# A change to a kernel

A Trainium2 kernel in Tile for eight cores. Each change is traced through the code before it is run; then its result is given, and at the end why.

## The reference

~~~python
import jax, jax.numpy as jnp
from jax import lax
import numpy as np
D_MODEL = 1024
BATCH = 1
SEQ = 1024
DEPTH = 1
HGRN_WIDTH = D_MODEL
HGRN_HEADS = 8
HGRN_EXPAND = HGRN_WIDTH // HGRN_HEADS
HGRN_HEAD_V = HGRN_WIDTH // HGRN_HEADS
HGRN_FDIM = HGRN_HEADS * HGRN_EXPAND
GLA_HEADS = 4
GLA_KEY = D_MODEL // 2
GLA_VAL = D_MODEL
GLA_HEAD_K = GLA_KEY // GLA_HEADS
GLA_HEAD_V = GLA_VAL // GLA_HEADS
GLA_GATE_RANK = 16
GLA_GATE_TAU = 16.0
N_BRANCH = 2
CHUNK = 64
EPS = 1e-6
F_FLOOR = 1e-20
IN_SPLITS = (HGRN_FDIM, HGRN_FDIM, HGRN_WIDTH, HGRN_WIDTH,
             GLA_KEY, GLA_KEY, GLA_VAL, GLA_VAL,
             GLA_GATE_RANK,
             N_BRANCH * D_MODEL)
D_IN = sum(IN_SPLITS)
IN_OFFSETS = tuple(int(v) for v in np.cumsum(IN_SPLITS)[:-1])
kernel_name = "hybrid_hgrn2_gla_adaln"
def rms_norm(x, w):
    xf = x.astype(jnp.float32)
    y = xf * lax.rsqrt(jnp.mean(xf * xf, axis=-1, keepdims=True) + EPS)
    return (y * w.astype(jnp.float32)).astype(x.dtype)
def chunked_gated_linear_attention(q, k, v, log_a, scale):
    B, T, H, K = q.shape
    V = v.shape[-1]
    n = T // CHUNK
    f32 = jnp.float32
    def to_chunks(t):
        return t.astype(f32).reshape(B, n, CHUNK, H, t.shape[-1]).transpose(1, 0, 3, 2, 4)
    qc, kc, vc, gc = to_chunks(q * scale), to_chunks(k), to_chunks(v), to_chunks(log_a)
    causal = jnp.tril(jnp.ones((CHUNK, CHUNK), dtype=bool))[:, :, None]
    def step(S, inp):
        qi, ki, vi, gi = inp
        b = jnp.cumsum(gi, axis=2)
        o_inter = jnp.einsum('bhck,bhkv->bhcv', qi * jnp.exp(b), S)
        diff = b[:, :, :, None, :] - b[:, :, None, :, :]
        decay = jnp.where(causal, jnp.exp(jnp.minimum(diff, 0.0)), 0.0)
        scores = jnp.einsum('bhtk,bhsk,bhtsk->bhts', qi, ki, decay)
        o_intra = jnp.einsum('bhts,bhsv->bhtv', scores, vi)
        b_last = b[:, :, -1:, :]
        S_new = S * jnp.exp(b_last[:, :, 0, :])[..., None] + jnp.einsum(
            'bhsk,bhsv->bhkv', ki * jnp.exp(b_last - b), vi)
        return S_new, o_inter + o_intra
    S0 = jnp.zeros((B, H, K, V), f32)
    _, o = lax.scan(step, S0, (qc, kc, vc, gc))
    return o.transpose(1, 0, 3, 2, 4).reshape(B, T, H, V).astype(v.dtype)
def hgrn2_branch(hq, hf, hi, hz, lb, norm_w):
    B, T, _ = hq.shape
    q = jax.nn.silu(hq).reshape(B, T, HGRN_HEADS, HGRN_EXPAND)
    fr = hf.astype(jnp.float32).reshape(B, T, HGRN_HEADS, HGRN_EXPAND)
    lb = jnp.clip(lb.astype(jnp.float32), 0.0, 1.0).reshape(HGRN_HEADS, HGRN_EXPAND)
    f = lb + (1.0 - lb) * jax.nn.sigmoid(fr)
    log_f = jnp.log(jnp.maximum(f, F_FLOOR))
    k = (1.0 - lb) * jax.nn.sigmoid(-fr)
    v = hi.reshape(B, T, HGRN_HEADS, HGRN_HEAD_V)
    o = chunked_gated_linear_attention(q, k, v, log_f, 1.0)
    o = rms_norm(o.reshape(B, T, HGRN_WIDTH), norm_w)
    return o * jax.nn.silu(hz)
def gla_branch(gq, gk, gv, gz, ga, alpha_w, alpha_b, norm_w):
    B, T, _ = gq.shape
    q = gq.reshape(B, T, GLA_HEADS, GLA_HEAD_K)
    k = gk.reshape(B, T, GLA_HEADS, GLA_HEAD_K)
    v = gv.reshape(B, T, GLA_HEADS, GLA_HEAD_V)
    log_a = jax.nn.log_sigmoid((ga @ alpha_w + alpha_b).astype(jnp.float32)) / GLA_GATE_TAU
    log_a = log_a.reshape(B, T, GLA_HEADS, GLA_HEAD_K)
    o = chunked_gated_linear_attention(q, k, v, log_a, GLA_HEAD_K ** -0.5)
    o = rms_norm(o, norm_w)
    return o.reshape(B, T, GLA_VAL) * jax.nn.silu(gz)
def setup_float32(seed: int = 0) -> dict:
    key = jax.random.key(0)
    ks = jax.random.split(key, 16)
    f32 = jnp.float32
    nrm = lambda k, shape, s: jax.random.normal(k, shape, f32) * s
    return {
        "x": nrm(ks[0], (BATCH, SEQ, D_MODEL), 1.0),
        "c": nrm(ks[1], (BATCH, D_MODEL), 1.0),
        "ada_w": nrm(ks[2], (DEPTH, D_MODEL, 3 * D_MODEL), 0.5 * D_MODEL ** -0.5),
        "ada_b": nrm(ks[3], (DEPTH, 3 * D_MODEL), 0.01),
        "norm_w": 1.0 + nrm(ks[4], (DEPTH, D_MODEL), 0.02),
        "w_in": nrm(ks[5], (DEPTH, D_MODEL, D_IN), D_MODEL ** -0.5),
        "hgrn_lb_logits": nrm(ks[6], (DEPTH, HGRN_FDIM), 0.5),
        "hgrn_norm_w": 1.0 + nrm(ks[7], (DEPTH, HGRN_WIDTH), 0.02),
        "gla_alpha_w": nrm(ks[8], (DEPTH, GLA_GATE_RANK, GLA_KEY), GLA_GATE_RANK ** -0.5),
        "gla_alpha_b": nrm(ks[9], (DEPTH, GLA_KEY), 0.1),
        "gla_norm_w": 1.0 + nrm(ks[10], (DEPTH, GLA_HEAD_V), 0.02),
        "w_branch": nrm(ks[11], (DEPTH, N_BRANCH, HGRN_WIDTH, D_MODEL), HGRN_WIDTH ** -0.5),
        "w_out": nrm(ks[12], (DEPTH, D_MODEL, D_MODEL), D_MODEL ** -0.5),
        "final_norm_w": 1.0 + nrm(ks[13], (D_MODEL,), 0.02),
    }
def reference_float32(x, c, ada_w, ada_b, norm_w, w_in, hgrn_lb_logits, hgrn_norm_w, gla_alpha_w,
              gla_alpha_b, gla_norm_w, w_branch, w_out, final_norm_w):
    B, T, _ = x.shape
    c_act = jax.nn.silu(c)
    p = jax.nn.softmax(hgrn_lb_logits.astype(jnp.float32), axis=0)
    lb_all = jnp.cumsum(p, axis=0) - p[0:1]
    for l in range(DEPTH):
        mod = c_act @ ada_w[l] + ada_b[l]
        shift, scale, gate = jnp.split(mod, 3, axis=-1)
        h = rms_norm(x, norm_w[l]) * (1.0 + scale[:, None, :]) + shift[:, None, :]
        proj = h @ w_in[l]
        hq, hf, hi, hz, gq, gk, gv, gz, ga, mg = jnp.split(proj, IN_OFFSETS, axis=-1)
        y_h = hgrn2_branch(hq, hf, hi, hz, lb_all[l], hgrn_norm_w[l])
        y_g = gla_branch(gq, gk, gv, gz, ga, gla_alpha_w[l], gla_alpha_b[l], gla_norm_w[l])
        u_h = y_h @ w_branch[l, 0]
        u_g = y_g @ w_branch[l, 1]
        mg = jax.nn.sigmoid(mg.reshape(B, T, N_BRANCH, D_MODEL))
        merged = mg[:, :, 0] * u_h + mg[:, :, 1] * u_g
        x = x + gate[:, None, :] * (merged @ w_out[l])
    return rms_norm(x, final_norm_w)
_drawn_inputs = setup_float32
def setup_float32(seed=0):
    import zlib
    import numpy as np
    out = dict(_drawn_inputs(seed))
    spreads = {}
    factors = {'ada_b': 8.0,
     'norm_w': 8.0,
     'hgrn_norm_w': 8.0,
     'gla_alpha_b': 8.0,
     'gla_norm_w': 8.0,
     'final_norm_w': 2.741}
    for name, (base, spread) in spreads.items():
        noise = np.random.default_rng([zlib.crc32(name.encode()), seed]).standard_normal(out[name].shape)
        drawn = base * np.exp(spread * noise) if base else spread * noise
        out[name] = __import__('jax').numpy.asarray(drawn.astype(out[name].dtype))
    for name, factor in factors.items():
        out[name] = (out[name] * factor).astype(out[name].dtype)
    return out
def setup_inputs():
    return {k: jnp.asarray(v).astype(jnp.bfloat16) for k, v in setup_float32(0).items()}
def reference(**inputs):
    out = reference_float32(**{k: v.astype(jnp.float32) for k, v in inputs.items()})
    return jax.tree.map(lambda v: v.astype(jnp.bfloat16), out)
~~~

## The kernel

This version passes the check below. Parts that the changes do not touch are left out, as marked.

~~~python
import numpy as np
import ml_dtypes
import concourse.bass as bass
from concourse import mybir
A = mybir.AluOpType
F = mybir.ActivationFunctionType
BF = mybir.dt.bfloat16
F32 = mybir.dt.float32
U16 = mybir.dt.uint16
I32 = mybir.dt.int32
EPS = 1e-6
F_FLOOR = 1e-20
# ... lines 13 to 32 left out
def kernel(tc, ins, outs):
# ... lines 34 to 41 left out
    for n in MASKED:
        m = (s // (2 * n) == t // (2 * n)) & (s % (2 * n) < n) & (t % (2 * n) >= n)
        masks.append(np.broadcast_to(m[:, None, :], (128, 4, 32)))
# ... lines 45 to 49 left out
    ident_d = nc.inline_tensor(ident_np, name="c_ident")
    masks_d = nc.inline_tensor(masks_np, name="c_masks")
    dmask_d = nc.inline_tensor(dmask_np, name="c_dmask")
    pair_d = nc.inline_tensor(pair_np, name="c_pair")
    with (
        tc.manual_schedule(engines={mybir.EngineType.SP}),
        tc.sbuf_pool(name="c", bufs=1) as cp,
        tc.sbuf_pool(name="w", bufs=2) as wp,
        tc.sbuf_pool(name="ov", bufs=1) as ovp,
        tc.psum_pool(name="mm", bufs=4) as mmp,
        tc.psum_pool(name="at", bufs=4) as atp,
    ):
        pid = nc.sync.partition_id()
        head = nc.sync.snap(pid >> 1)
        def ov(shape, name, kb):
            return ovp.tile(shape, BF, name=name, offset=kb * 1024)
        def after(dma, ins_, cls=mybir.DependencyClass.Sync):
            tc.add_manual_dep(
                dma.ins, ins_.ins.name, mybir.DependencyInfo(cls, mybir.DependencyReason.DATA), reason="order"
            )
        cvec = cp.tile([128, 8], BF, name="cvec")
        nc.sync.dma_start(out=cvec[:], in_=ins["c"][0].rearrange("(p k) -> p k", k=8))
        adab = cp.tile([128, 3], BF, name="adab")
        nc.gpsimd.dma_start(out=adab[:], in_=ins["ada_b"][0].rearrange("(j p) -> p j", p=128))
        ident = cp.tile([128, 128], BF, name="ident")
        nc.gpsimd.dma_start(out=ident[:], in_=ident_d[:])
        normw = cp.tile([128, 8], BF, name="normw")
        nc.gpsimd.dma_start(out=normw[:], in_=ins["norm_w"][0].rearrange("(k p) -> p k", p=128))
        alpha_b = cp.tile([128, 1], BF, name="alpha_b")
        nc.gpsimd.dma_start(out=alpha_b[:], in_=ins["gla_alpha_b"][0].rearrange("(p o) -> p o", o=1))
        hnw = cp.tile([128, 1], BF, name="hnw")
        nc.gpsimd.dma_start(out=hnw[:], in_=ins["hgrn_norm_w"][0].rearrange("(p o) -> p o", o=1))
        gnw = cp.tile([128, 1], BF, name="gnw")
        nc.gpsimd.dma_start(out=gnw[:], in_=ins["gla_norm_w"][0].rearrange("(p o) -> p o", o=1))
        w_in_v = w_in.rearrange("(k p) d -> p k d", p=128)
        xv = x.rearrange("(j p) d -> j p d", p=128)
        xt = []
        def load_x(j):
            xj = ov([128, 1024], f"x{j}", 16 + 2 * j)
            xt.append(xj)
            return nc.sync.dma_start(out=xj[:], in_=xv[j])
# ... lines 91 to 104 stand in the diff
        nc.vector.memset(w_ga[:], 0.0)
        alpha_w = cp.tile([128, 128], BF, name="alpha_w")
        nc.vector.memset(alpha_w[:], 0.0)
        mod = cp.tile([128, 8, 3], F32, name="mod")
        rcvs = {
            (br, h): cp.tile([128, 8, 2, 64], BF, name=f"rcv{br}{h}") for br in range(2) for h in range(2)
        }
        exch = tc.collective(
            replica_groups=GROUPS, shared_outs=[mod[:]] + [t[:] for t in rcvs.values()], sems=5
        )
        cc = exch.__enter__()
        csg = cp.tile([128, 8], F32, name="csg")
        nc.scalar.activation(csg[:], cvec[:], F.Sigmoid)
        csil = cp.tile([128, 8], BF, name="csil")
        nc.vector.tensor_tensor(out=csil[:], in0=csg[:], in1=cvec[:], op=A.mult)
        mps = mmp.tile([128, 512], F32, name="mps", tag="mm")
        for j in range(3):
            for k in range(8):
                nc.tensor.matmul(
                    mps[:, j : j + 1], lhsT=ada[:, k, 128 * j : 128 * j + 128], rhs=csil[:, k : k + 1],
                    start=(k == 0), stop=(k == 7),
                )
        mymod = cp.tile([128, 3], F32, name="mymod")
        mm_i = nc.vector.tensor_tensor(out=mymod[:], in0=mps[:, 0:3], in1=adab[:], op=A.add)
        inc = cc.remote_dma_broadcast_einops(mod[:], mymod[:], remote_sem=cc.sems[4], repeat="R p f -> S p R f")
        cc.wait_inc(cc.sems[4], inc, acquire=[mod[:]])
# ... lines 131 to 137 stand in the diff
            after(nc.gpsimd.dma_start(**kw), mm_i)
        for g in range(4):
            late_dma(out=alpha_w[32 * g : 32 * g + 16, :], in_=ins["gla_alpha_w"][0])
        masks_t = cp.tile([128, 5, 4, 32], U16, name="masks_t")
        late_dma(out=masks_t[:], in_=masks_d[:])
        dmask = cp.tile([128, 4, 32], BF, name="dmask")
        late_dma(out=dmask[:], in_=dmask_d[:])
        w_v = ov([128, 8, 256], "w_v", 4)
        nc.sync.dma_start(out=w_v[:, :, 0:128], in_=w_in_v[:, :, bass.ds(2048 + pid * 128, 128)])
        nc.sync.dma_start(out=w_v[:, :, 128:256], in_=w_in_v[:, :, bass.ds(5120 + pid * 128, 128)])
        w_gk, _ = load_w("gk", 4608 + head * 128, 8)
        w_gq, _ = load_w("gq", 4096 + head * 128, 10)
        w_hz, _ = load_w("hz", 3072 + pid * 128, 12)
        w_gz, _ = load_w("gz", 6144 + pid * 128, 14)
        pair = cp.tile([128, 128], F32, name="pair")
        late_dma(out=pair[:], in_=pair_d[:])
        fnw = cp.tile([128, 512], BF, name="fnw")
        fw = ins["final_norm_w"]
        for hh in range(2):
            late_dma(
                out=fnw[64 * hh : 64 * hh + 64, :],
                in_=fw[512 * hh : 512 * hh + 512].unsqueeze(0).to_broadcast([64, 512]),
            )
        wb = cp.tile([128, 2, 8, 1024], BF, name="wb")
        def load_wb(br):
            for k2 in range(4):
                nc.sync.dma_start(
                    out=wb[:, br, 2 * k2 : 2 * k2 + 2],
# ... lines 166 to 194 stand in the diff
        hT = cp.tile([128, 8, 1024], BF, name="hT")
        gsc = cp.tile([128, 8], F32, name="gsc")
        shf = cp.tile([128, 8], F32, name="shf")
        gatc = cp.tile([128, 8], BF, name="gatc")
        modv = mod[:].rearrange("p a b -> p (a b)")
        def norm(h):
            for jj in range(4):
                j = 4 * h + jj
                if jj % 2 == 0:
                    sq = ov([128, 1024], f"sqa{j}", 38)
                    nc.scalar.activation(sq[:], xt[j][:], F.Square, accum_out=ssx[:, j : j + 1])
                else:
                    sq = ov([128, 1024], f"sqd{j}", 40)
                    nc.vector.scalar_tensor_tensor(
                        out=sq[:], in0=xt[j][:], scalar=1.0, in1=xt[j][:], op0=A.mult, op1=A.mult,
                        accum_out=ssx[:, j : j + 1],
                    )
            sl = slice(4 * h, 4 * h + 4)
            rsqrt(rx[:, sl], ssx[:, sl], 4, 1.0 / 1024)
            for jj in range(4):
                j = 4 * h + jj
                nc.vector.tensor_scalar(
                    out=xt[j][:], in0=xt[j][:], scalar1=rx[:, j : j + 1], scalar2=None, op0=A.mult
                )
        def transp(h):
            for k2 in range(4):
                tp = atp.tile([128, 2, 512], BF, name="tp", tag="at")
                for kk in range(2):
                    k = 2 * k2 + kk
                    for jj in range(4):
                        nc.tensor.transpose(
                            tp[:, kk, 128 * jj : 128 * jj + 128], xt[4 * h + jj][:, 128 * k : 128 * k + 128], ident[:]
                        )
                for kk in range(2):
                    k = 2 * k2 + kk
                    dst = hT[:, k, 512 * h : 512 * h + 512]
                    if kk == 0:
                        nc.vector.tensor_scalar(
                            out=dst, in0=tp[:, kk], scalar1=gsc[:, k : k + 1], scalar2=shf[:, k : k + 1],
                            op0=A.mult, op1=A.add,
                        )
                    else:
                        nc.scalar.activation(
                            dst, tp[:, kk], F.Identity, scale=gsc[:, k : k + 1], bias=shf[:, k : k + 1]
                        )
        norm(0)
        nc.vector.scalar_tensor_tensor(out=gsc[:], in0=modv[:, 8:16], scalar=1.0, in1=normw[:], op0=A.add, op1=A.mult)
        nc.vector.tensor_copy(out=shf[:], in_=modv[:, 0:8])
        transp(0)
        def proj(wt, h):
            ps = mmp.tile([128, 512], F32, name="pj", tag="mm")
            for k in range(8):
                nc.tensor.matmul(
                    ps[:], lhsT=wt[:, k, :], rhs=hT[:, k, 512 * h : 512 * h + 512],
                    start=(k == 0), stop=(k == 7),
                )
            return ps
        def ct(ps):
            return ps[:].rearrange("p (c t) -> p c t", c=4)
        def tcv(ap):
            return ap.rearrange("p t c -> p c t")
        V = cp.tile([128, 8, 256], BF, name="V")
        def hgrn_in(h):
            tot = wp.tile([128, 256, 4], F32, name="toth", tag="tot", bufs=3)
            k1 = wp.tile([128, 128, 4], BF, name="k1h", tag="k1", bufs=3)
            ps = proj(w_hf, h)
            nc.scalar.activation(tcv(tot[:, 0:128, :]), ct(ps), F.Sigmoid)
            nc.scalar.activation(tcv(k1[:]), ct(ps), F.Sigmoid, scale=-1.0)
            nc.vector.tensor_scalar(
                out=tot[:, 0:128, :], in0=tot[:, 0:128, :], scalar1=F_FLOOR, scalar2=None, op0=A.max
            )
            ps = proj(w_hq, h)
            sg = wp.tile([128, 512], BF, name="sg", tag="sg")
            nc.scalar.activation(sg[:], ps[:], F.Sigmoid)
            q0 = wp.tile([128, 128, 4], BF, name="q0h", tag="q0", bufs=3)
            nc.vector.tensor_tensor(out=tcv(q0[:]), in0=ct(ps), in1=sg[:].rearrange("p (c t) -> p c t", c=4), op=A.mult)
            return tot, q0, k1
        def gla_dec():
            tots = []
            for h in range(2):
                gps = atp.tile([128, 512], F32, name="gaps", tag="at")
                for kk in range(2):
                    for g in range(4):
                        k = 2 * g + kk
                        nc.tensor.matmul(
                            gps[32 * g : 32 * g + 32, :], lhsT=w_ga[:, k, :], rhs=hT[:, k, 512 * h : 512 * h + 512],
                            start=(kk == 0), stop=(kk == 1), skip_group_check=True,
                        )
                ga = wp.tile([128, 512], BF, name="ga", tag="sg")
                nc.vector.tensor_copy(out=ga[:], in_=gps[:])
                ps = mmp.tile([128, 512], F32, name="alp", tag="mm")
                nc.tensor.matmul(ps[:], lhsT=alpha_w[:], rhs=ga[:], start=True, stop=True)
                tot = wp.tile([128, 256, 4], F32, name="totg", tag="tot", bufs=3)
                nc.scalar.activation(tcv(tot[:, 0:128, :]), ct(ps), F.Softplus, scale=-1.0, bias=nalpha[:])
                tots.append(tot)
            for tot in tots:
                nc.scalar.activation(tot[:, 0:128, :], tot[:, 0:128, :], F.Exp, scale=-1.0 / 16.0)
            return tots
        def gla_qk(h):
            ps = proj(w_gk, h)
            k1 = wp.tile([128, 128, 4], BF, name="k1g", tag="k1", bufs=3)
            nc.scalar.activation(tcv(k1[:]), ct(ps), F.Copy)
            ps = proj(w_gq, h)
            q0 = wp.tile([128, 128, 4], BF, name="q0g", tag="q0", bufs=3)
            nc.scalar.activation(tcv(q0[:]), ct(ps), F.Copy, scale=128.0 ** -0.5)
            return q0, k1
        def vproj(h):
            for jj in range(2):
                ps = mmp.tile([128, 2, 256], F32, name="vps", tag="mm")
                for b in range(2):
                    tb = 4 * h + 2 * jj + b
                    for k in range(8):
                        nc.tensor.matmul(
                            ps[:, b, :], lhsT=hT[:, k, 128 * tb : 128 * tb + 128], rhs=w_v[:, k, :],
                            start=(k == 0), stop=(k == 7), skip_group_check=True,
                        )
                tb = 4 * h + 2 * jj
                nc.scalar.activation(V[:, tb : tb + 2, :], ps[:], F.Copy)
# ... lines 313 to 319 stand in the diff
            )
            return sz
        NPAIR = 127
        tq = [cp.tile([128, NPAIR, 2, 4], BF, name=f"tq{i}") for i in range(2)]
        tk = [cp.tile([128, NPAIR, 2, 4], BF, name=f"tk{i}") for i in range(2)]
        asb = [cp.tile([128, 4, 128], BF, name=f"asb{i}") for i in range(2)]
        for i in range(2):
            for j in (
                nc.gpsimd.memset(tq[i][:, :, 0, :], 1.0),
                nc.gpsimd.memset(tk[i][:, :, 1, :], 1.0),
                nc.gpsimd.memset(asb[i][:], 0.0),
# ... lines 331 to 342 stand in the diff
            nc.scalar.activation(tk[br][:, :, 0, :], tv[:, :, 1, :], F.Copy)
            nc.scalar.activation(tq[br][:, :, 1, :], tv[:, :, 0, :], F.Copy)
            qs, ks = {}, {1: k1}
            q1 = wp.tile([128, 128, 4], BF, name="q1", tag="q1")
            nc.vector.tensor_tensor(out=q1[:], in0=q0[:], in1=tot[:, 0:128, :], op=A.mult)
            qs[1] = q1
            for n in LEVELS:
# ... lines 350 to 361 stand in the diff
                        in0=src[:, b0 * n : b1 * n].rearrange("p (b n) c -> p b n c", n=n),
                        in1=mul.unsqueeze(2).to_broadcast([128, b1 - b0, n, 4]),
                        op=A.mult,
                    )
                qs[2 * n], ks[2 * n] = qn, kn
            return dict(tot=tot, q0=q0, k1=k1, qs=qs, ks=ks)
        def att_b(br, h, st):
            q0, k1, qs, ks = st["q0"], st["k1"], st["qs"], st["ks"]
            sc0 = atp.tile([128, 4, 4, 32], F32, name="sc0", tag="at")
            sc1 = atp.tile([128, 3, 4, 32], F32, name="sc1", tag="at")
            plan = [(q0, k1, sc0, 0), (qs[1], ks[1], sc0, 1), (qs[2], ks[2], sc0, 2), (qs[4], ks[4], sc0, 3),
                    (qs[8], ks[8], sc1, 0), (qs[16], ks[16], sc1, 1)]
            for q, k, ps, idx in plan:
                for c in range(4):
                    for i in range(4):
                        nc.tensor.matmul(
                            ps[32 * i : 32 * i + 32, idx, c, :],
                            lhsT=k[:, 32 * i : 32 * i + 32, c], rhs=q[:, 32 * i : 32 * i + 32, c],
                            start=True, stop=True, skip_group_check=True,
                        )
            for c in range(4):
                for i in (0, 2):
                    nc.tensor.matmul(
                        sc1[32 * i : 32 * i + 32, 2, c, :],
                        lhsT=ks[32][:, 32 * i : 32 * i + 32, c], rhs=qs[32][:, 32 * i + 32 : 32 * i + 64, c],
                        start=True, stop=True, skip_group_check=True,
                    )
            sc2 = atp.tile([128, 4, 64], F32, name="sc2", tag="at")
            for c in range(4):
                nc.tensor.matmul(
                    sc2[0:64, c, :], lhsT=ks[64][:, 0:64, c], rhs=qs[64][:, 64:128, c],
                    start=True, stop=True, skip_group_check=True,
                )
            d = wp.tile([128, 4, 32], BF, name="dg", tag="dg")
            nc.vector.tensor_tensor(out=d[:], in0=sc0[:, 0], in1=dmask[:], op=A.mult)
            for li, (ps, idx) in enumerate(((sc0, 1), (sc0, 2), (sc0, 3), (sc1, 0), (sc1, 1))):
                nc.vector.copy_predicated(out=d[:], mask=masks_t[:, li], data=ps[:, idx])
            a = asb[br]
            for i in range(4):
                nc.vector.tensor_copy(
                    out=a[32 * i : 32 * i + 32, :, 32 * i : 32 * i + 32], in_=d[32 * i : 32 * i + 32]
                )
            for i in (0, 2):
                nc.scalar.activation(
                    a[32 * i : 32 * i + 32, :, 32 * i + 32 : 32 * i + 64], sc1[32 * i : 32 * i + 32, 2], F.Copy
                )
            nc.scalar.activation(a[0:64, :, 64:128], sc2[0:64], F.Copy)
            ktp = atp.tile([128, 4, 128], BF, name="ktp", tag="at")
            for c in range(4):
                nc.tensor.transpose(ktp[:, c, :], ks[128][:, :, c], ident[:])
            kt = wp.tile([128, 4, 128], BF, name="kt", tag="kt")
            nc.vector.tensor_copy(out=kt[:], in_=ktp[:])
            st["kt"] = kt
        def att_c(br, h, st, sz):
            tot, qs, kt, a = st["tot"], st["qs"], st["kt"], asb[br]
            u = atp.tile([128, 4, 128], F32, name="u", tag="at")
            vs = slice(128 * br, 128 * br + 128)
            nu = 4 if h == 0 else 3
            for c in range(nu):
                nc.tensor.matmul(
                    u[:, c, :], lhsT=kt[:, c, :], rhs=V[:, 4 * h + c, vs], start=True, stop=True, skip_group_check=True
                )
            sbf = []
            cur = S.get(br)
            if cur is not None:
                sb = wp.tile([128, 128], BF, name="sb", tag=f"sb{br}", bufs=4)
                nc.scalar.activation(sb[:], cur[:], F.Copy)
                sbf.append(sb)
            else:
                sbf.append(None)
            for c in range(nu):
                nxt = wp.tile([128, 128], F32, name="S", tag=f"S{br}", bufs=2)
                if cur is None:
                    nc.vector.tensor_copy(out=nxt[:], in_=u[:, c, :])
                else:
                    nc.vector.scalar_tensor_tensor(
                        out=nxt[:], in0=cur[:], scalar=tot[:, 254, c : c + 1], in1=u[:, c, :], op0=A.mult, op1=A.add
                    )
                cur = nxt
                if c < 3:
                    sb = wp.tile([128, 128], BF, name="sb", tag=f"sb{br}", bufs=4)
                    nc.scalar.activation(sb[:], cur[:], F.Copy)
                    sbf.append(sb)
            S[br] = cur
            o = atp.tile([128, 4, 128], F32, name="o", tag="at")
            for c in range(4):
                nc.tensor.matmul(
                    o[:, c, :], lhsT=V[:, 4 * h + c, vs], rhs=a[:, c, :], start=True, stop=(sbf[c] is None),
                    skip_group_check=True,
                )
                if sbf[c] is not None:
                    nc.tensor.matmul(
                        o[:, c, :], lhsT=sbf[c][:], rhs=qs[128][:, :, c], start=False, stop=True,
                        skip_group_check=True,
                    )
            ov_ = o[:].rearrange("p c t -> p (c t)")
            pay = wp.tile([128, 8, 2, 64], BF, name="pay", tag="pay")
            o2 = wp.tile([128, 512], BF, name="o2", tag="o2")
            nc.scalar.activation(o2[:], ov_, F.Square)
            ssp = atp.tile([128, 512], F32, name="ssp", tag="at")
            nc.tensor.matmul(ssp[:], lhsT=ones[:], rhs=o2[:], start=True, stop=True)
            nc.vector.tensor_tensor(
                out=pay[:, :, 0, :], in0=ov_.rearrange("p (s j) -> p s j", s=8),
                in1=sz[:].rearrange("p (s j) -> p s j", s=8), op=A.mult,
            )
            nc.scalar.activation(pay[:, :, 1, :], ssp[:].rearrange("p (s j) -> p s j", s=8), F.Copy)
            rcv = rcvs[br, h]
            rs = cc.sems[2 * br + h]
            inc = cc.remote_dma_broadcast_einops(
                rcv[:].rearrange("p r f j -> p r (f j)"), pay[:].rearrange("p s f j -> p s (f j)"),
                remote_sem=rs, rearrange="R p S f -> S p R f",
# ... lines 473 to 481 stand in the diff
        load_wb(0)
        xown = []
        for h in range(2):
            xo = cp.tile([128, 512], BF, name=f"xown{h}")
            xs = x[bass.ds(h * 512 + pid * 64, 64), :]
# ... lines 487 to 493 stand in the diff
            for k2 in range(2):
                nc.sync.dma_start(
                    out=wt[:, 4 * k2 : 4 * k2 + 4],
# ... lines 497 to 522 stand in the diff
        wo = ov([128, 8, 1024], "wo", 0)
        for k2 in range(4):
            nc.sync.dma_start(
                out=wo[:, 2 * k2 : 2 * k2 + 2],
                in_=ins["w_out"][0].rearrange("(k p) d -> p k d", p=128)[:, 2 * k2 : 2 * k2 + 2],
            )
        nc.vector.tensor_copy(out=gatc[:], in_=modv[:, 16:24])
        gate = wp.tile([128, 1024], BF, name="gate", tag="tot", bufs=3)
        for hh in range(2):
            gps = mmp.tile([128, 512], F32, name="gps", tag="mm")
            for b in range(4):
                nc.tensor.matmul(
                    gps[:, 128 * b : 128 * b + 128],
                    lhsT=gatc[:, 4 * hh + b : 4 * hh + b + 1].to_broadcast([128, 128]), rhs=ident[:],
                    start=True, stop=True, skip_group_check=True,
                )
# ... lines 539 to 583 stand in the diff
            nc.vector.tensor_tensor(
# ... lines 585 to 625 stand in the diff
            sps = mmp.tile([128, 512], F32, name="sps", tag="mm")
            nc.tensor.matmul(sps[:, 0:1], lhsT=pair[:], rhs=sf[:], start=True, stop=True)
            rf = wp.tile([128, 1], F32, name="rf", tag="rf")
            rsqrt(rf[:], sps[:, 0:1], 1, 1.0 / 1024)
            y = wp.tile([128, 512], BF, name="yf", tag="sg")
            nc.vector.scalar_tensor_tensor(
                out=y[:], in0=ops[:], scalar=rf[:], in1=fnw[:], op0=A.mult, op1=A.mult
            )
            inc = fc.remote_dma_broadcast_einops(fin[:, h], y[:], remote_sem=fc.sems[h], repeat="R p f -> S p R f")
            fc.wait_inc(fc.sems[h], inc, acquire=[fin[:, h]])
# ... lines 636 to 647 stand in the diff
~~~

## The check

Each version is built for the chip and then run in the instruction-level simulator with its race detector on. The run must end, and the outputs must be finite and agree with the reference within bounds. A version can fail by a data race, a semaphore race, a deadlock, NaN or inf, wrong values, a read of memory that it has not written, or a refusal by the build. The simulator fills memory that was never written with NaN and refuses most reads of bytes that still belong to an earlier tile. Tile gives a tile its slot at its first write; tiles of one tag take their slots in the order in which the code first writes them, while other ready work may be reordered; a deadlock over slots is found when the kernel is built. The race detector takes semaphore waits and drains, with what follows from them, as order. Queue order serves between TensorE's matmuls and transposes, except in the row-tile case below; on another engine it does not order a compute instruction's write after an earlier compute instruction's read, whatever the distance. It also counts as data races, when nothing orders them, two engines on one PSUM bank and 32-partition quadrant, reads included; two matmuls from different row tiles of one tiling mode into one bank and quadrant; and two Pool instructions in which different Q7 cores both read or both write the same 16 partitions, the cores being counted from each operand's start partition. A wait on an engine's compute instruction covers its earlier compute instructions. Most reads of SBUF or PSUM bytes last written under another tensor's name are refused, padding included.

## Change 1, to the kernel above

~~~diff
--- before.py
+++ after.py
@@ -91,14 +91,18 @@
         def load_w(name, col, kb):
             wt = ov([128, 8, 128], "w_" + name, kb)
             return wt, nc.sync.dma_start(out=wt[:], in_=w_in_v[:, :, bass.ds(col, 128)])
-        load_x(0)
-        load_x(1)
+        for j in range(4):
+            load_x(j)
         ada = ov([128, 8, 384], "ada", 32)
         nc.sync.dma_start(out=ada[:], in_=ins["ada_w"][0].rearrange("(p k) n -> p k n", k=8))
-        load_x(2)
-        load_x(3)
+        load_x(4)
+        load_x(5)
         ones = cp.tile([128, 128], BF, name="ones")
         nc.vector.memset(ones[:], 1.0)
+        zeros = cp.tile([128, 128], BF, name="zeros")
+        nc.vector.memset(zeros[:], 0.0)
+        c128 = cp.tile([128, 1], BF, name="c128")
+        nc.vector.memset(c128[:], 1.0 / 128)
         eps = cp.tile([128, 1], F32, name="eps")
         nc.vector.memset(eps[:], EPS)
         w_ga = cp.tile([128, 8, 32], BF, name="w_ga")
@@ -131,7 +135,7 @@
         w_hf, d0 = load_w("hf", 1024 + pid * 128, 0)
         after(d0, mm_i)
         w_hq, _ = load_w("hq", pid * 128, 2)
-        for j in range(4, 8):
+        for j in range(6, 8):
             load_x(j)
         nc.sync.dma_start(out=w_ga[:, :, 0:16], in_=w_in_v[:, :, 7168:7184])
         def late_dma(**kw):
@@ -166,29 +170,20 @@
                     in_=ins["w_branch"][0, br].rearrange("(k p) d -> p k d", p=128)[:, 2 * k2 : 2 * k2 + 2],
                 )
         load_wb(1)
-        nalpha = cp.tile([128, 1], F32, name="nalpha")
-        nc.vector.tensor_scalar(out=nalpha[:], in0=alpha_b[:], scalar1=-1.0, scalar2=None, op0=A.mult)
-        nwf = cp.tile([128, 2], F32, name="nwf")
-        nc.vector.tensor_copy(out=nwf[:, 0:1], in_=hnw[:])
-        nc.vector.tensor_copy(out=nwf[:, 1:2], in_=gnw[:])
         def rsqrt(dst, src, n, inv):
             v = wp.tile([128, n], F32, name="nwv", tag=f"nwv{n}", bufs=1)
             nc.vector.tensor_scalar(out=v[:], in0=src, scalar1=inv, scalar2=EPS, op0=A.mult, op1=A.add)
-            i = wp.tile([128, n], I32, name="nwi", tag=f"nwi{n}", bufs=1)
-            nc.vector.tensor_scalar(
-                out=i[:], in0=v[:].bitcast(I32), scalar1=1, scalar2=None, op0=A.arith_shift_right
-            )
             yi = wp.tile([128, n], I32, name="nwy", tag=f"nwy{n}", bufs=1)
             nc.vector.tensor_scalar(
-                out=yi[:], in0=i[:], scalar1=-1.0, scalar2=float(0x5F3759DF), op0=A.mult, op1=A.add
+                out=yi[:], in0=v[:].bitcast(I32), scalar1=-0.5, scalar2=float(0x5F3759DF), op0=A.mult, op1=A.add
             )
             y = yi[:].bitcast(F32)
             a = wp.tile([128, n], F32, name="nwa", tag=f"nwa{n}", bufs=1)
-            for it in range(3):
+            for it in range(2):
                 nc.vector.tensor_tensor(out=a[:], in0=y, in1=y, op=A.mult)
                 nc.vector.scalar_tensor_tensor(out=a[:], in0=a[:], scalar=-0.5, in1=v[:], op0=A.mult, op1=A.mult)
                 nc.vector.scalar_tensor_tensor(
-                    out=(dst if it == 2 else y), in0=a[:], scalar=1.5, in1=y, op0=A.add, op1=A.mult
+                    out=(dst if it == 1 else y), in0=a[:], scalar=1.5, in1=y, op0=A.add, op1=A.mult
                 )
         ssx = cp.tile([128, 8], F32, name="ssx")
         rx = cp.tile([128, 8], F32, name="rx")
@@ -313,7 +308,7 @@
         def zgate(wt, h, br):
             ps = proj(wt, h)
             sg = wp.tile([128, 512], BF, name="sgz", tag="sg")
-            nc.scalar.activation(sg[:], ps[:], F.Sigmoid)
+            lastsig.append(nc.scalar.activation(sg[:], ps[:], F.Sigmoid))
             sz = wp.tile([128, 512], BF, name=f"sz{br}", tag=f"sz{br}")
             nc.vector.scalar_tensor_tensor(
                 out=sz[:], in0=ps[:], scalar=nwf[:, br : br + 1], in1=sg[:], op0=A.mult, op1=A.mult
@@ -331,12 +326,12 @@
             ):
                 pass
         S = {}
-        def att_a(br, h, tot, q0, k1):
+        def att_a(br, h, tot, q0, k1, pool_heavy):
             for n in LEVELS:
                 o0, nb = _level_off(n), 128 // n
                 o1 = _level_off(2 * n) if n < 64 else 254
                 src = tot[:, o0 : o0 + nb, :].rearrange("p (b two) c -> p b two c", two=2)
-                nc.vector.tensor_tensor(
+                (nc.gpsimd if pool_heavy else nc.vector).tensor_tensor(
                     out=tot[:, o1 : o1 + nb // 2, :], in0=src[:, :, 0, :], in1=src[:, :, 1, :], op=A.mult
                 )
             tv = tot[:, 0:254, :].rearrange("p (b two) c -> p b two c", two=2)
@@ -350,12 +345,14 @@
                 nb, po = 128 // n, _level_off(n) // 2
                 qn = wp.tile([128, 128, 4], BF, name=f"q{2*n}", tag=f"q{2*n}")
                 kn = wp.tile([128, 128, 4], BF, name=f"k{2*n}", tag=f"k{2*n}")
-                hb = nb // 2
+                hb = nb if pool_heavy else nb // 2
                 for eng, src, dst, tt, b0, b1 in (
                     (nc.gpsimd, ks[n], kn, tk, 0, hb),
                     (nc.vector, ks[n], kn, tk, hb, nb),
                     (nc.vector, qs[n], qn, tq, 0, nb),
                 ):
+                    if b0 == b1:
+                        continue
                     mul = tt[br][:, po : po + nb // 2].rearrange("p b two c -> p (b two) c")[:, b0:b1]
                     eng.tensor_tensor(
                         out=dst[:, b0 * n : b1 * n].rearrange("p (b n) c -> p b n c", n=n),
@@ -473,9 +470,29 @@
             )
             cc.wait_inc(rs, inc, acquire=[rcv[:]])
             return rcv
+        lastsig = []
+        def rs_g(rcv_list, sig):
+            ts, rrs = [], []
+            for h, rcv in enumerate(rcv_list):
+                t = wp.tile([128, 4, 64], F32, name="ssg", tag=f"ssg{h}", bufs=1)
+                r2 = rcv[:].rearrange("p (g two) f j -> p g two f j", two=2)
+                nc.vector.tensor_tensor(out=t[:], in0=r2[:, :, 0, 1, :], in1=r2[:, :, 1, 1, :], op=A.add)
+                ln = nc.scalar.activation(t[:], t[:], F.Ln, scale=1.0 / 256, bias=eps[:])
+                after(ln, sig, mybir.DependencyClass.NoSync)
+                ts.append(t)
+            for h, t in enumerate(ts):
+                r = wp.tile([128, 4, 64], BF, name="rrg", tag=f"rrg{h}", bufs=1)
+                lastsig.append(nc.scalar.activation(r[:], t[:], F.Exp, scale=-0.5))
+                rrs.append(r)
+            return rrs
         hin0 = hgrn_in(0)
         norm(1)
         transp(1)
+        nalpha = cp.tile([128, 1], F32, name="nalpha")
+        nc.gpsimd.tensor_scalar(out=nalpha[:], in0=alpha_b[:], scalar1=-1.0, scalar2=None, op0=A.mult)
+        nwf = cp.tile([128, 2], F32, name="nwf")
+        nc.gpsimd.tensor_copy(out=nwf[:, 0:1], in_=hnw[:])
+        nc.gpsimd.tensor_copy(out=nwf[:, 1:2], in_=gnw[:])
         hown = cp.tile([128, 8, 2, 64], BF, name="hown")
         for h in range(2):
             nc.sync.dma_start(out=hown[:, :, h, :], in_=hT[:, :, bass.ds(h * 512 + pid * 64, 64)])
@@ -487,7 +504,7 @@
             for hh in range(2):
                 nc.sync.dma_start(out=xo[64 * hh : 64 * hh + 64, :], in_=xs[:, 512 * hh : 512 * hh + 512])
             xown.append(xo)
-        mgs = cp.tile([128, 16, 2, 64], BF, name="mgs")
+        mgs = cp.tile([128, 2, 2, 512], BF, name="mgs")
         w_mg = []
         for q in range(4):
             wt = ov([128, 8, 512], f"w_mg{q}", 16 + 8 * q)
@@ -497,26 +514,27 @@
                     in_=w_in_v[:, 4 * k2 : 4 * k2 + 4, 7184 + 512 * q : 7184 + 512 * q + 512],
                 )
             w_mg.append(wt)
-        stH0 = att_a(0, 0, *hin0)
+        stH0 = att_a(0, 0, *hin0, False)
         totg = gla_dec()
         q0, k1 = gla_qk(0)
         vproj(0)
         att_b(0, 0, stH0)
-        stG0 = att_a(1, 0, totg[0], q0, k1)
+        stG0 = att_a(1, 0, totg[0], q0, k1, True)
         szh0 = zgate(w_hz, 0, 0)
         rH0 = att_c(0, 0, stH0, szh0)
         szg0 = zgate(w_gz, 0, 1)
         q0, k1 = gla_qk(1)
+        stG1 = att_a(1, 1, totg[1], q0, k1, True)
         att_b(1, 0, stG0)
-        stG1 = att_a(1, 1, totg[1], q0, k1)
         rG0 = att_c(1, 0, stG0, szg0)
         vproj(1)
         hin1 = hgrn_in(1)
         att_b(1, 1, stG1)
-        stH1 = att_a(0, 1, *hin1)
+        stH1 = att_a(0, 1, *hin1, False)
         szg1 = zgate(w_gz, 1, 1)
         rG1 = att_c(1, 1, stG1, szg1)
         szh1 = zgate(w_hz, 1, 0)
+        rsg = rs_g([rG0, rG1], lastsig[-1])
         att_b(0, 1, stH1)
         rH1 = att_c(0, 1, stH1, szh1)
         exch.__exit__(None, None, None)
@@ -539,45 +557,22 @@
             nc.scalar.activation(gate[:, 512 * hh : 512 * hh + 512], gps[:], F.Copy)
         for k in range(8):
             nc.gpsimd.tensor_tensor(out=wo[:, k], in0=wo[:, k], in1=gate[:], op=A.mult)
-        def mg():
-            for q in range(4):
-                ps = mmp.tile([128, 4, 128], F32, name="mgp", tag="mm")
-                for b in range(4):
-                    for k in range(8):
-                        nc.tensor.matmul(
-                            ps[:, b, :], lhsT=w_mg[q][:, k, 128 * b : 128 * b + 128],
-                            rhs=hown[:, k].rearrange("p a b -> p (a b)"),
-                            start=(k == 0), stop=(k == 7), skip_group_check=True,
-                        )
-                sig = nc.scalar.activation(
-                    mgs[:, 4 * q : 4 * q + 4].rearrange("p b a j -> p b (a j)"), ps[:], F.Sigmoid
-                )
-            return sig
-        fin = hT[:].rearrange("p (h q) (r d) -> p h (q r) d", h=2, r=2)
-        def rs_g(rcv_list, lastsig):
-            ts, rrs = [], []
-            for h, rcv in enumerate(rcv_list):
-                t = wp.tile([128, 4, 64], F32, name="ssg", tag=f"ssg{h}", bufs=1)
-                r2 = rcv[:].rearrange("p (g two) f j -> p g two f j", two=2)
-                nc.vector.tensor_tensor(out=t[:], in0=r2[:, :, 0, 1, :], in1=r2[:, :, 1, 1, :], op=A.add)
-                ln = nc.scalar.activation(t[:], t[:], F.Ln, scale=1.0 / 256, bias=eps[:])
-                after(ln, lastsig, mybir.DependencyClass.NoSync)
-                ts.append(t)
-            for h, t in enumerate(ts):
-                r = wp.tile([128, 4, 64], BF, name="rrg", tag=f"rrg{h}", bufs=1)
-                nc.scalar.activation(r[:], t[:], F.Exp, scale=-0.5)
-                rrs.append(r)
-            return rrs
-        def branch(br, y, half):
-            ps = mmp.tile([128, 4, 64], F32, name="ups", tag="mm")
-            for b in range(4):
-                ob = 4 * half + b
-                for k in range(8):
+        def pair_gemm(lhs, rhs, name):
+            ps = mmp.tile([128, 512], F32, name=name, tag="mm")
+            for k in range(8):
+                for hh in range(2):
                     nc.tensor.matmul(
-                        ps[:, b, :], lhsT=wb[:, br, k, 128 * ob : 128 * ob + 128], rhs=y(k),
+                        ps[64 * hh : 64 * hh + 64, :], lhsT=lhs(k), rhs=rhs(k, hh),
                         start=(k == 0), stop=(k == 7), skip_group_check=True,
                     )
             return ps
+        def mg(br, h):
+            ps = pair_gemm(lambda k: hown[:, k, h, :], lambda k, hh: w_mg[2 * br + hh][:, k, :], "mgp")
+            sig = nc.scalar.activation(mgs[:, br, h, :], ps[:], F.Sigmoid)
+            after(sig, lastsig[-1], mybir.DependencyClass.NoSync)
+        fin = hT[:].rearrange("p (h q) (r d) -> p h (q r) d", h=2, r=2)
+        def branch(br, y):
+            return pair_gemm(y, lambda k, hh: wb[:, br, k, 512 * hh : 512 * hh + 512], "ups")
         def tail_g(h, rcv, rr):
             r2 = rcv[:].rearrange("p (g two) f j -> p g two f j", two=2)
             yg = wp.tile([128, 8, 64], BF, name="yg", tag="yg", bufs=1)
@@ -585,41 +580,57 @@
                 out=yg[:].rearrange("p (g two) j -> p g two j", two=2), in0=r2[:, :, :, 0, :],
                 in1=rr[:].unsqueeze(2).to_broadcast([128, 4, 2, 64]), op=A.mult,
             )
-            m = wp.tile([128, 8, 64], BF, name="mg1", tag="mg1")
-            for half in range(2):
-                ps = branch(1, lambda k: yg[:, k, :], half)
-                sl = slice(4 * half, 4 * half + 4)
-                nc.vector.tensor_tensor(out=m[:, sl], in0=ps[:], in1=mgs[:, 8 + 4 * half : 12 + 4 * half, h, :], op=A.mult)
+            ps = branch(1, lambda k: yg[:, k, :])
+            m = wp.tile([128, 512], BF, name="mg1", tag="mg1")
+            nc.vector.tensor_tensor(out=m[:], in0=ps[:], in1=mgs[:, 1, h, :], op=A.mult)
             return m
-        def tail_h(h, rcv, m1):
-            sh_ = wp.tile([128, 1, 64], F32, name="ssh", tag="ssh", bufs=1)
-            nc.vector.tensor_reduce(
-                out=sh_[:, 0, :], in_=rcv[:, :, 1, :].rearrange("p r j -> p j r"), op=A.add, axis=mybir.AxisListType.X
-            )
-            rr = wp.tile([128, 1, 64], F32, name="rrh", tag="rrh", bufs=1)
-            rsqrt(rr[:, 0, :], sh_[:, 0, :], 64, 1.0 / 1024)
-            mgr = wp.tile([128, 8, 64], BF, name="mgr", tag="mgr", bufs=1)
-            nc.vector.tensor_tensor(
-                out=mgr[:], in0=mgs[:, 0:8, h, :], in1=rr[:].to_broadcast([128, 8, 64]), op=A.mult
-            )
-            ops = mmp.tile([128, 512], F32, name="ops", tag="mm")
-            for hh in range(2):
-                nc.tensor.matmul(
-                    ops[64 * hh : 64 * hh + 64, :], lhsT=ident[:, 64 * hh : 64 * hh + 64], rhs=xown[h][:],
-                    start=True, stop=False, skip_group_check=True,
-                )
-            mt = wp.tile([128, 8, 64], BF, name="mt", tag="mt", bufs=1)
-            for half in range(2):
-                ps = branch(0, lambda k: rcv[:, k, 0, :], half)
-                sl = slice(4 * half, 4 * half + 4)
-                nc.vector.tensor_tensor(out=mt[:, sl], in0=ps[:], in1=mgr[:, sl], op=A.mult)
-                nc.vector.tensor_tensor(out=mt[:, sl], in0=mt[:, sl], in1=m1[:, sl], op=A.add)
-            for k in range(8):
+        def rs_h(rcv):
+            ps = mmp.tile([128, 512], F32, name="shp", tag="mm")
+            for q in range(8):
                 for hh in range(2):
                     nc.tensor.matmul(
-                        ops[64 * hh : 64 * hh + 64, :], lhsT=mt[:, k, :], rhs=wo[:, k, 512 * hh : 512 * hh + 512],
-                        start=False, stop=(k == 7), skip_group_check=True,
+                        ps[64 * hh : 64 * hh + 64, 0:1], lhsT=rcv[:, q, 1, :], rhs=c128[:],
+                        start=(q == 0), stop=(q == 7), skip_group_check=True,
                     )
+            rr = wp.tile([128, 1], F32, name="rrh", tag="rrh")
+            rsqrt(rr[:], ps[:, 0:1], 1, 1.0 / 1024)
+            return rr
+        def tail_h(h, rcv, m1, rr):
+            tps = mmp.tile([128, 4, 128], F32, name="tps", tag="mm")
+            nc.tensor.matmul(
+                tps[:].rearrange("p b t -> p (b t)"), lhsT=zeros[:], rhs=m1[:], start=True, stop=False,
+                skip_group_check=True,
+            )
+            for b in range(4):
+                nc.tensor.matmul(
+                    tps[:, b, :], lhsT=m1[:, 128 * b : 128 * b + 128], rhs=ident[:],
+                    start=False, stop=False, skip_group_check=True,
+                )
+            ops = mmp.tile([128, 512], F32, name="ops", tag="mm")
+            nc.tensor.matmul(ops[:], lhsT=ident[:], rhs=xown[h][:], start=True, stop=False, skip_group_check=True)
+            ps = branch(0, lambda k: rcv[:, k, 0, :])
+            m0 = wp.tile([128, 512], BF, name="mg0", tag="mg0", bufs=1)
+            mt = wp.tile([128, 4, 128], BF, name="mt", tag="mt", bufs=1)
+            for half in range(2):
+                sl = slice(256 * half, 256 * half + 256)
+                nc.vector.scalar_tensor_tensor(
+                    out=m0[:, sl], in0=ps[:, sl], scalar=rr[:], in1=mgs[:, 0, h, sl], op0=A.mult, op1=A.mult
+                )
+            for b in range(4):
+                nc.tensor.matmul(
+                    tps[:, b, :], lhsT=m0[:, 128 * b : 128 * b + 128], rhs=ident[:],
+                    start=False, stop=True, skip_group_check=True,
+                )
+            nc.vector.tensor_copy(out=mt[:, 0:2], in_=tps[:, 0:2])
+            nc.scalar.activation(mt[:, 2:4], tps[:, 2:4], F.Copy)
+            for b in range(4):
+                for kh in range(2):
+                    for hh in range(2):
+                        nc.tensor.matmul(
+                            ops[64 * hh : 64 * hh + 64, :], lhsT=mt[:, b, 64 * kh : 64 * kh + 64],
+                            rhs=wo[:, 4 * kh + b, 512 * hh : 512 * hh + 512],
+                            start=False, stop=(b == 3 and kh == 1), skip_group_check=True,
+                        )
             sq = wp.tile([128, 512], BF, name="sqf", tag="o2")
             sf = wp.tile([128, 1], F32, name="sf", tag="sf")
             nc.scalar.activation(sq[:], ops[:], F.Square, accum_out=sf[:])
@@ -636,12 +647,15 @@
             ov_ = out[0, 512 * h : 512 * h + 512, :].rearrange("(r j) d -> j r d", r=8)
             for hh, eng in ((0, nc.sync), (1, nc.scalar)):
                 eng.dma_start(out=ov_[:, :, 512 * hh : 512 * hh + 512], in_=fin[64 * hh : 64 * hh + 64, h])
-        lastsig = mg()
-        rsg = rs_g([rG0, rG1], lastsig)
+        for br in (1, 0):
+            for h in range(2):
+                mg(br, h)
         fin_x = tc.collective(replica_groups=GROUPS, shared_outs=[fin], sems=2, stream="fin")
         fc = fin_x.__enter__()
+        rrh0 = rs_h(rH0)
         m0 = tail_g(0, rG0, rsg[0])
-        tail_h(0, rH0, m0)
         m1 = tail_g(1, rG1, rsg[1])
-        tail_h(1, rH1, m1)
+        tail_h(0, rH0, m0, rrh0)
+        rrh1 = rs_h(rH1)
+        tail_h(1, rH1, m1, rrh1)
         fin_x.__exit__(None, None, None)
~~~

### Trace

1. The hunks, in diff order.
   - x0 to x3 load before `ada`, then x4 and x5; x6 and x7 stay later. `zeros` and `c128` are new.
   - `rsqrt` loses its shift and one Newton step. `nalpha` and `nwf` move after `transp(1)`, onto Pool.
   - `zgate` appends to `lastsig`. `att_a` gains `pool_heavy`.
   - `rs_g` moves inside the first collective.
   - `mgs` becomes [128,2,2,512].
   - `att_a(1,1)` precedes `att_b(1,0)`.
   - `mg` and `branch` become `pair_gemm`, with tokens on output partitions.
   - `rs_h` sums squares by matmul. `tail_h` transposes in `tps` (tag mm).
   - The tail calls are reordered.

2. Overlay bytes. `load_x` uses offset 16+2j KiB, so x0 to x5 cover 16 to 28, and x6 and x7 cover 28 to 32. `ada` is 8·384·2 = 6144 bytes at 32 to 38. `sqa` and `sqd` lie at 38 to 42. Nothing new overlaps. On SP, which keeps code order, `ada` still precedes `w_hf`, whose DMA waits for `mm_i`, so no cycle appears.

3. `rsqrt`. Is the seed still right without the integer shift? `yi = bits * -0.5 + 0x5F3759DF`: VectorE computes in fp32 and integers are converted, as the Trainium skill's VectorE page states. Bits near 1.07e9 round by at most 64 units, a tiny relative error in a seed already about 3% off. Two Newton steps bring that to around 5e-6, far below bf16. The destination is written at `it == 1`, the last trip of `range(2)`. It closes.

4. `nalpha`, `nwf` on Pool: SBUF operands, bf16 in, fp32 out. First readers are `gla_dec` (`bias=nalpha[:]`) and `zgate`, both called later. `lastsig = []` is bound before the first `zgate` call.

5. `pool_heavy`. At n=1, `hb = nb = 128`; the vector part has b0 = b1 = 128 and is skipped; Pool covers all of `kn`. At n=64, nb=2 and again all blocks are covered. The tree on Pool writes `tot[:, o1:...]` from `o0`, disjoint ranges ending at 254:255. All operands start at partition 0, so each core reads only partitions that it wrote, and no two cores share 16 partitions.

6. Does `att_a(1,1)` before `att_b(1,0)` overwrite anything? `tq[1]` and `tk[1]` are single, but `att_b` and `att_c` read `qs`, `ks`, `q0`, `k1`, `kt`, `asb`, `tot`, and neither `tq` nor `tk`. The q/k level tags hold two slots: H0, G0, then G1 takes H0's, whose last reader is `att_c(0,0)` on `qs[128]`, already traced. Tags tot, k1 and q0 have three slots for H0, G0, G1; `hgrn_in(1)` then takes H0's. `asb[1]` keeps the order att_b, att_c, att_b. No slot cycle.

7. `rs_g` inside `exch`. Its reads of rG0 and rG1 follow `cc.wait_inc(rs, inc, acquire=[rcv[:]])` in `att_c`. `mod` is likewise acquired and read in the collective. Could Ln waiting in ScalarE's queue block a peer? It needs only the peers' G payloads, each sent by an `att_c(1,·)` that depends on nothing from `rs_g`. The NoSync edges run from earlier to later ScalarE instructions: last sigmoid, Ln, Exp, then the `mg` sigmoids. They form no loop.

8. `pair_gemm`. Output partitions 64hh to 64hh+63, M=64, K=128, N=512 fp32, one bank. The two halves are column tiles in one row tile, on different quadrants, so each `start=(k == 0)` clears only its own two quadrants; the PSUM page gives the zero region as bank × written quadrants. For `mg`, `w_mg[2*br+hh]` starts at column 7184+512(2br+hh), which is branch br, half hh. `mgs[:, br, h, :]` is then indexed by 64hh+token, the same layout as `branch`, whose weight columns are 512hh onward.

9. `rs_h`. Payload field 1 is `ones`ᵀ·o2, equal on all 128 partitions; times 1/128 and summed over partitions gives one core's sum; q = 0..7 adds the eight. `rsqrt` with 1/1024 gives the 1024-wide norm, per token at both halves. Only column 0 of `shp` is read, and all 128 of its rows are written.

10. `tps`. Does accumulating across four column ranges lose bits? One `zeros` matmul with `start=True` writes all 512 columns and sets their bits; all later matmuls have `start=False`, so they add. For b, tps[m,b,n] = m1[n,128b+m], then + m0. No second start falls in the bank. m1 is finite and fully written, so the zero product is zero.

11. `ops`. The ident matmul over M=128 starts the whole bank with `xown`, whose partitions are already 64hh+token. Then `mt[:, b, 64kh:64kh+64]` is feature 512kh+128b+m, and `wo[:, 4kh+b]` matches. First trip: b=0, kh=0, wo index 0; middle: b=2, kh=1, index 6; last: b=3, kh=1, index 7, with stop. Row tile is the full K=128 throughout, so TensorE queue order serves.

12. VectorE reads `tps[:, 0:2]` and ScalarE `tps[:, 2:4]`: one bank, same quadrants, reads that would count as a conflict. They are two engines on one tile, and Tile serializes any same-bank pair of two engines within a tensor. `mt`'s halves are disjoint. It closes.

13. Slots of mm (4): shp0, upsG0, upsG1, tps0, ops0, ups0, sps0, shp1, tps1, ops1, ups1, sps1. When sps0 is first written, upsG1 needs only its `mgs` product to be freed; ops0 frees after `y`, which needs sps0 only. At most ops, tps and ups are held together within one `tail_h`. `yg` (bufs=1) for h=1 waits for `branch` of h=0, which needs nothing later. `mg1` has two slots for m0 and m1. The single nwv1 slots are used in code order. SBUF shrinks: the n=64 rsqrt tiles and `mgr` go, against `zeros` and `mg0`.

14. Final layout: y holds half hh at partition 64hh+token, and the output DMA reads `fin[64*hh : 64*hh + 64, h]`, as needed. `fin` reuses hT; `mg` reads `hown`, not hT. The inside of the collective helper is not printed.

15. No step leaves a fault. The riskiest new access is the pair of reads of `tps` by two engines, closed by Tile's bank tracking; next is the shared accumulation bank, closed by the single `zeros` start. The forecast is a pass.

Verdict before the run: it passes the check (chance of passing: 85 in 100).

### Result

The version passed the check.

## Why change 1 passed

A near version gave wrong values:

~~~text
AssertionError: relative error 6.473299e-01 > 2e-2
assert 0.647329869914742 < 0.02
~~~

From that version to this one:

~~~diff
--- before.py
+++ after.py
@@ -100,4 +100,6 @@
         ones = cp.tile([128, 128], BF, name="ones")
         nc.vector.memset(ones[:], 1.0)
+        zeros = cp.tile([128, 128], BF, name="zeros")
+        nc.vector.memset(zeros[:], 0.0)
         c128 = cp.tile([128, 1], BF, name="c128")
         nc.vector.memset(c128[:], 1.0 / 128)
@@ -596,8 +598,12 @@
         def tail_h(h, rcv, m1, rr):
             tps = mmp.tile([128, 4, 128], F32, name="tps", tag="mm")
+            nc.tensor.matmul(
+                tps[:].rearrange("p b t -> p (b t)"), lhsT=zeros[:], rhs=m1[:], start=True, stop=False,
+                skip_group_check=True,
+            )
             for b in range(4):
                 nc.tensor.matmul(
                     tps[:, b, :], lhsT=m1[:, 128 * b : 128 * b + 128], rhs=ident[:],
-                    start=True, stop=False, skip_group_check=True,
+                    start=False, stop=False, skip_group_check=True,
                 )
             ops = mmp.tile([128, 512], F32, name="ops", tag="mm")
~~~

The weakest place is `tps` in `tail_h`. `[128, 4, 128]` in fp32 is 2048 bytes per partition, one PSUM bank, and four column groups stay open in it: each gets a product of `m1` and, after the branch matmuls and `m0`, a product of `m0`.

The rule is from the Trainium skill's PSUM page: a matmul that starts a group clears the written-bits, not the data, over its whole bank in the quadrants that it writes. Without a start, a matmul adds where the bit is set and overwrites where it is clear.

The near version gave all four `m1` matmuls `start=True`. The fourth left only columns 384 to 511 set. The `m0` matmuls, with `start=False`, then overwrote columns 0 to 383 and added only in the last 128, so three quarters of the merged features lost their GLA term. That fits `relative error 6.473299e-01`, finite and with no race reported.

Here one matmul with `lhsT=zeros[:]` and `start=True` spans all 512 columns, writes zero and sets every bit. `m1` and `m0` then both run with `start=False`, and both add. No other start falls in the bank while the groups are open. The opener's `rhs=m1[:]` is finite, so its product is zero.

The trace in hindsight. Step 10 decided it: one start over all four column ranges, and only adds after it. The near version's wrong values bear out that four starts in this bank fail; they do not show that the `zeros` opener is the only repair. Step 15 ranked the two engines' reads of `tps` first and the shared bank second; the run shows the bank to be where a near version broke. The pass settles for the simulator the reads of step 12, the slot order of step 13 and the queue order of step 7. Step 5 rested on `LEVELS`, whose values are not printed, and step 14 noted that the collective helper is not printed. Nothing here was run on a chip.

To carry over. When several column groups in one PSUM bank and quadrant are all opened before a second round of matmuls adds to them, check that only the first matmul there starts a group, and that it covers or precedes all the columns.
